# A change to a kernel

A Trainium2 kernel in raw Bass. Each change is traced through the code before it is run; then its result is given, and at the end why.

## The inputs

From the reference program:

~~~python
D_MODEL = 1024
BATCH = 1
SEQ = 512
DEPTH = 2
N_EVEN = (DEPTH + 1) // 2
N_ODD = DEPTH // 2
MEM_LEN = 256
NORM_EPS = 1e-6
MLA_HEADS = 8
MLA_NOPE = 64
MLA_ROPE = 32
MLA_QK = MLA_NOPE + MLA_ROPE
MLA_V = 64
MLA_Q_RANK = 384
MLA_KV_RANK = 256
ROPE_BASE = 10000.0
Q_BLOCK = 128
RW_HEADS = 8
RW_HEAD = 64
RW_DIM = RW_HEADS * RW_HEAD
RW_DECAY_LORA = 64
RW_AAA_LORA = 64
RW_GATE_LORA = 128
RW_LN_EPS = 64e-5
MLA_IN = MLA_Q_RANK + MLA_KV_RANK + MLA_ROPE
RW_IN = 3 * RW_DIM + RW_DECAY_LORA + RW_AAA_LORA + RW_GATE_LORA
EVEN_IN = MLA_IN + RW_IN
EVEN_MIX = MLA_HEADS * MLA_V + RW_DIM
SSM_INNER = 2 * D_MODEL
SSM_HEAD = 64
SSM_HEADS = SSM_INNER // SSM_HEAD
SSM_GROUPS = 4
SSM_STATE = 128
SSM_CONV = 4
SSM_CHUNK = 256
SSM_CONV_DIM = SSM_INNER + 2 * SSM_GROUPS * SSM_STATE
ODD_IN = SSM_INNER + SSM_CONV_DIM + SSM_HEADS
X_HEADS = 4
X_HEAD = 128
X_DIM = X_HEADS * X_HEAD
FFN_HIDDEN = -((-8 * D_MODEL) // (3 * 256)) * 256
CHUNK = 64
HEAD_DIM = 64
H_SPARSE = 8
def setup_inputs(seed=0):
    out = dict(first_inputs(seed))
    for name, value in second_inputs(seed + 1).items():
        if name != "x":
            out[name + "_2"] = value
    return out
def setup_inputs(seed=0):
    import zlib
    import numpy as np
    out = dict(_drawn_inputs(seed))
    spreads = {}
    factors = {'mla_q_norm': 6.497,
     'mla_kv_norm': 4.877,
     'mla_q_hnorm': 6.539,
     'mla_k_hnorm': 7.034,
     'rw_a0': 2.773,
     'rw_ln_b': 4.328,
     'ssm_conv_b': 2.854,
     'xa_norm_x': 6.011,
     'xa_norm_mem': 4.43,
     'xa_q_hnorm': 6.008,
     'xa_k_hnorm': 6.376,
     'mod_b_2': 4.435,
     'norm1_g_2': 7.006,
     'norm2_g_2': 5.481,
     'forget_bias_2': 2.905,
     'conv_b_2': 8.0,
     'final_g_2': 2.729}
    for name, (base, spread) in spreads.items():
        noise = np.random.default_rng([zlib.crc32(name.encode()), seed]).standard_normal(out[name].shape)
        drawn = base * np.exp(spread * noise) if base else spread * noise
        out[name] = jnp.asarray(drawn.astype(out[name].dtype))
    for name, factor in factors.items():
        out[name] = (out[name] * factor).astype(out[name].dtype)
    return out
~~~

## The kernel

This version passes the check below. Parts that the changes do not touch are left out, as marked.

~~~python
from contextlib import ExitStack
import numpy as np
import concourse.bass as bass
from concourse import mybir
F32 = mybir.dt.float32
F32R = mybir.dt.float32r
I32 = mybir.dt.int32
ALU = mybir.AluOpType
ACT = mybir.ActivationFunctionType
AX = mybir.AxisListType.X
ds = bass.ds
P = 128
S = 512
ST = S // P
D = 1024
DT = D // P
EPS = 1e-6
NEG = -1e30
MEM = 256
MT = MEM // P
# ... lines 21 to 30 left out
X_H, X_HD = 4, 128
# ... lines 32 to 39 left out
A_X, A_H, A_RING = 0, 4096, 8192
A_CONST = A_RING + 2 * SLOT
A_WORK = A_CONST + 5760
# ... lines 43 to 48 left out
    def __init__(self, W, widths, col0=0, pair=0, tokens=0, parts=None):
        self.KT = W.shape[0] // P
        self.view = W.rearrange("(t p) n -> p t n", p=P)
        self.widths, self.tokens = list(widths), tokens
        self.parts = []
        at = col0
# ... lines 55 to 66 left out
    def __init__(self, job, c, t0, n, slot):
        self.job, self.c, self.t0, self.n, self.slot = job, c, t0, n, slot
class Link:
    def __init__(self, eng, sem):
        self.eng, self.sem, self.base, self.n = eng, sem, 0, 0
# ... lines 72 to 74 left out
    def mark(self, ins):
        self.n += 1
        ins.then_inc(self.sem, 1)
# ... lines 78 to 84 left out
        work = nc.sbuf_base
# ... lines 86 to 88 left out
        self.W = ctx.enter_context(nc.sbuf_tensor("work", [P, A_END - A_WORK], F32))
        assert nc.sbuf_base == work + 4 * (A_END - A_WORK)
        self.PS = ctx.enter_context(nc.psum_tensor("banks", [P, 8, 512], F32))
# ... lines 92 to 95 left out
        self.X = self.view(A_X, 8, 512)
        self.H = self.view(A_H, 8, 512)
        self.const_at = A_CONST
        self.cols = {}
        self.plan = []
        self.at = 0
# ... lines 102 to 145 left out
        self.plan = plan
# ... lines 147 to 156 left out
    def keep_busy(self, pe, bank, n):
        for _ in range(n):
            pe.matmul(self.PS[:, bank, 0:P], self.ident, self.ones, start=True, stop=True)
# ... lines 160 to 163 left out
    def __init__(self, k):
        self.k = k
    def __enter__(self):
        k = self.k
        self.free = list(k.pools[k.parity])
# ... lines 169 to 178 left out
    def signals(self, n):
        out, self.free = self.free[:n], self.free[n:]
        return out if n > 1 else out[0]
class Stream:
    def __init__(self, k, jobs, halves_at, opening=(), beside=None, closing=(), idle_first=3):
        self.idle_first = idle_first
        self.k, self.jobs, self.opening, self.beside, self.closing = k, jobs, opening, beside, closing
        self.halves = k.split_view(halves_at, SLOTS, 2, SLICE)
        self.slices, self.chunks, tiles = [], [], 0
# ... lines 188 to 194 left out
        first = jobs[0][0].slice0
# ... lines 196 to 266 left out
    def walk(self, ahead, side, rate, beside=iter(())):
# ... lines 268 to 295 left out
        for work in (*pending, beside, *(side(part, None, None) for part in self.closing)):
# ... lines 297 to 304 left out
        link = Link(dve, self.step)
# ... lines 306 to 339 left out
class Finish:
    flush, rate, after = None, 2, None
    def of(self, stream, job):
        self.stream, self.job = stream, job
    def signals(self, st):
        self.freed = st.signals(1)
    def ready(self, pe, c, t):
        if self.after and c == 0:
            self.after.await_high(pe, t)
# ... lines 349 to 351 left out
    def begin(self, act):
        pass
    def await_free(self, eng, c):
        eng.wait_ge(self.freed, c + 1)
    def tensor(self, pe, c, t):
        pass
    def tensor_end(self, pe):
        pass
    def scalar(self, act, q, c):
        yield from ()
# ... lines 362 to 376 stand in the diff
            yield from self.side.scalar(act, c)
# ... lines 378 to 388 left out
    def __init__(self, T, src, hi, lo, after=None):
        self.T, self.src, self.hi, self.lo, self.after = T, src, hi, lo, after
    def signals(self, st):
        self.rounded, self.halved = st.signals(2)
    def tensor(self, pe):
        pass
# ... lines 395 to 409 left out
class Rms:
    def __init__(self, k, T, src, gain, halves, squares_at, n_squares, rows_at, tmp, n_tmp, dim, shift=None):
        self.k, self.T, self.src, self.gain, self.shift, self.turn = k, T, src, gain, shift, 0
        self.split = halves is not None
        if self.split:
            self.hi, self.lo = halves
        self.dim, self.tmp, self.n_tmp = dim, tmp, n_tmp
        self.sq, self.n_squares = k.view(squares_at, n_squares, S), n_squares
        small = k.view(rows_at, 3, ST)
        self.mean, self.root, self.t = small[:, 0, :], small[:, 1, :], small[:, 2, :]
        self.n_folded, self.n_sums = 0, T
    def fold_first(self, n):
        self.n_folded, self.n_sums = n, self.T - n + 1
    def signals(self, st):
        (self.squared, self.summed, self.averaged, self.rooted, self.inverted, self.spread, self.scaled, self.rounded,
         self.halved, self.folded) = st.signals(10)
# ... lines 426 to 447 left out
        total = self.square_at(0)
# ... lines 449 to 452 left out
    def sum_folded(self, pe, bank):
        pe.wait_ge(self.folded, (self.turn + 1) * (self.n_folded - 1))
        self.add_up(pe, 0, bank, True, self.n_folded == self.T)
    def add_up(self, pe, t, bank, first, last):
        self.bank = bank
# ... lines 458 to 463 left out
        self.rows = bank
# ... lines 465 to 472 left out
    def round(self, act, t):
        act.wait_ge(self.scaled, self.tiles(t + 1))
        src = self.tmp(t % self.n_tmp)
# ... lines 476 to 480 left out
    def rest(self, dve, t):
        dve.wait_ge(self.rounded, self.tiles(t + 1))
        src = self.tmp(t % self.n_tmp)
        if self.shift is None:
            ins = dve.tensor_tensor(self.lo(t), src, self.hi(t), ALU.subtract)
        else:
            ins = dve.scalar_tensor_tensor(out=self.lo(t), in0=src, scalar=self.shift(t), in1=self.hi(t), op0=ALU.add,
                                           op1=ALU.subtract)
        ins.then_inc(self.halved, 1)
    def finish_scalar(self, act, steps=1):
        self.root_of(act)
        for _ in range(steps):
# ... lines 493 to 496 left out
    def roots(self, dve, link):
        dve.wait_ge(self.summed, (self.turn + 1) * self.n_sums)
        sums = self.bank.rearrange("p (t n) -> p t n", n=P)[:, :, 0]
        dve.tensor_scalar(self.mean, sums, 1.0 / self.dim, EPS, ALU.mult, ALU.add).then_inc(self.averaged, 1)
        dve.wait_ge(self.rooted, self.turn + 1)
        inverse_root(dve, link, self.mean, self.root, self.t, self.inverted)
    def finish_vector(self, dve, link):
# ... lines 504 to 507 left out
    def scale(self, dve):
        for t in range(self.T + 1):
            if t < self.T:
                if self.split and t >= self.n_tmp:
                    dve.wait_ge(self.halved, self.tiles(t - self.n_tmp + 1))
                dve.scalar_tensor_tensor(out=self.tmp(t % self.n_tmp), in0=self.src(t), scalar=self.gain(t), in1=self.rows,
                                         op0=ALU.mult, op1=ALU.mult).then_inc(self.scaled, 1)
            if t >= 1 and self.split:
                self.rest(dve, t - 1)
            yield
    def await_high(self, eng, t):
# ... lines 519 to 524 stand in the diff
    def signals(self, st):
        self.rms.signals(st)
    def tensor(self, pe):
        self.rms.k.keep_busy(pe, 6, 8)
# ... lines 529 to 532 left out
    def vector(self, dve, link, q, c):
        yield from self.rms.scale(dve)
    def more(self, block):
        pass
class AddToX(Finish):
# ... lines 538 to 545 stand in the diff
        self.added = st.signals(1)
        if self.rms:
            self.rms.signals(st)
    def first(self, c):
        return sum(self.job.tiles(i) for i in range(c))
    def await_free(self, eng, c):
        eng.wait_ge(self.added, self.first(c + 1))
        if self.rms and not self.rms_later and c == len(self.job.widths) - 1:
            eng.wait_ge(self.rms.scaled, self.rms.T)
        if self.rider and c == 0:
            self.rider.await_added(eng, self.RIDES)
    def sums_bank(self):
        assert self.job.tiles(1) < 4
        return self.k.PS[:, (self.stream.first_chunk(self.job) + 1) % 2 * 4 + 3, :]
    def tensor(self, pe, c, t):
        if self.ahead and c == 0 and t == 5:
            self.ahead.multiply(pe, len(self.ahead.job.widths) - 1)
# ... lines 563 to 580 stand in the diff
                act.wait_ge(self.added, self.first(c) + j + 1)
                self.rms.square(act, self.first(c) + j)
# ... lines 583 to 587 left out
    def vector(self, dve, link, q, c):
        for j in range(self.job.tiles(c)):
            self.stream.await_tile(dve, q, j)
            x, bank = self.k.X[:, self.first(c) + j, :], self.stream.bank(q, j)
            if self.gate is None:
                ins = dve.tensor_tensor(x, bank, x, ALU.add)
            else:
                ins = dve.scalar_tensor_tensor(out=x, in0=bank, scalar=self.gate(self.first(c) + j), in1=x, op0=ALU.mult,
                                               op1=ALU.add)
# ... lines 597 to 603 stand in the diff
            yield from self.rider.vector(dve, link, self.RIDES, self.k.PS[:, q % 2 * 4, :])
        if self.rms and c == len(self.job.widths) - 1:
            yield from self.rms.finish_vector(dve, link)
class Rider:
    STEPS = DT + 3
    HALF = DT // 2
    def __init__(self, k, l, slot_at, sum_at):
        cc, bc = k.cols["c_2"], k.cols[f"mod_b_2{l}"]
        self.k, self.out, self.bias, self.x = k, k.mod[l], k.par[:, bc:bc + 48], k.par[:, cc:cc + DT]
        self.slot, self.sum = k.view(slot_at, DT, 512), k.view(sum_at, 512)
        self.W = k.dram["mod_w_2"][l].rearrange("(t p) n -> p t n", p=P)
    def signals(self, st):
        self.first_loaded, self.second_loaded, self.first_used, self.summed, self.made, self.added = st.signals(6)
    def load(self, act, i, half):
        rows = slice(half * self.HALF, (half + 1) * self.HALF)
        act.dma_start(self.slot[:, rows, :], self.W[:, rows, i * 512:(i + 1) * 512]).then_inc(
# ... lines 620 to 629 left out
    def vector(self, dve, link, i, bank):
        for t in range(DT):
# ... lines 632 to 634 left out
            else:
# ... lines 636 to 638 left out
                ins = dve.scalar_tensor_tensor(out=self.sum, in0=self.slot[:, t, :], scalar=self.x[:, t:t + 1],
# ... lines 640 to 662 left out
    def __init__(self, G, forget, attend, index):
        self.index = index
        self.G, self.forget, self.attend = G, forget, attend
    def of(self, stream, job):
        super().of(stream, job)
        self.attend.gates = self
    def first(self, c):
        return sum(self.job.tiles(i) for i in range(c))
# ... lines 671 to 688 left out
    def vector(self, dve, link, q, c):
        yield from ()
class Forget:
    LOW = 32
    def __init__(self, k, T, l, at, rows_at, pick_at):
        self.k, self.T, self.bias = k, T, k.bc[f"forget_bias{l}"].unsqueeze(1).to_broadcast([P, ST, 8])
        self.a, self.b = k.view(at, ST, 8), k.view(at + 32, ST, 8)
        self.sums = k.view(at + 64, ST, P)
        self.rows, self.pick = k.split_view(rows_at, S), k.split_view(pick_at, 8)
    def signals(self, st):
        self.step, self.ready, self.bent, self.summed, self.staged, self.turned, self.rounded, self.done = st.signals(8)
    def tensor(self, pe):
        pass
# ... lines 702 to 716 left out
        self.link = link = Link(dve, self.step)
# ... lines 718 to 731 left out
        for first in (0, self.LOW):
# ... lines 733 to 741 left out
    def round(self, act):
        act.wait_ge(self.turned, 1)
        act.activation(self.rows, self.turn_bank, ACT.Copy).then_inc(self.rounded, 1)
    def rest(self, dve):
        dve.wait_ge(self.rounded, 1)
        low = slice(self.LOW, self.LOW + 8)
# ... lines 748 to 751 left out
    def __init__(self, q, k, v, mask, keys, forget=None, number=0):
        self.q, self.k, self.v, self.mask, self.keys, self.forget, self.number = q, k, v, mask, keys, forget, number
class Attend:
    QB, KB, SB, TB, OB = 2, 3, (6, 7), (0, 1), (4, 5)
    def __init__(self, k, heads, scale, work_at, hi, lo, dk, dv, key_tiles, ready, masked=False, idle_first=0):
        self.idle_first = idle_first
        self.k, self.heads, self.scale, self.hi, self.lo, self.ready = k, heads, scale, hi, lo, ready
        self.dk, self.dv, self.key_tiles, self.masked = dk, dv, key_tiles, masked
        self.per, self.units, self.all_keys = P // dv, len(heads) * ST, key_tiles(ST - 1)
        n, take = self.all_keys * P, Region(k, work_at)
        self.qT, self.kT = [take(S) for _ in range(2)], [take(n) for _ in range(2)]
        self.prob, self.probT = ([take(n) for _ in range(2)] for _ in range(2))
        self.sm = [take(n) for _ in range(2)] if masked else None
        self.out_tiles = [take(ST, P) for _ in range(2)]
        self.top, self.total, self.inv = take(8), take(8), take(8)
        self.end = take.at
    def signals(self, st):
        (self.q_turned, self.q_ready, self.k_turned, self.k_ready, self.scored, self.peaked, self.exped, self.p_turned,
         self.p_taken, self.mixed, self.out_done, self.o_turned, self.o_rounded, self.o_ready, self.step) = st.signals(15)
# ... lines 771 to 776 left out
    def keys(self, u):
        return self.key_tiles(u % ST) * P
    def new_keys(self, h):
        return h == 0 or self.heads[h].keys != self.heads[h - 1].keys
    def bank(self, n):
        return self.k.PS[:, n, :]
# ... lines 783 to 806 left out
    def scores(self, pe, u):
        h, t = divmod(u, ST)
        n, keys = self.keys(u), self.heads[h].keys
# ... lines 810 to 815 left out
    def turn_p(self, pe, u):
# ... lines 817 to 822 left out
        m.then_inc(self.p_turned, 1)
    def mix(self, pe, u):
# ... lines 825 to 837 left out
            m = pe.transpose(self.bank(self.KB)[:, t * P:(t + 1) * P], self.out_tiles[p % 2][:, t, :], self.k.ident)
        m.then_inc(self.o_turned, 1)
# ... lines 840 to 854 stand in the diff
                self.turn_q(pe, h + 1)
                if self.new_keys(h + 1):
                    self.turn_k(pe, h + 1)
            if u + 2 < self.units:
                self.scores(pe, u + 2)
# ... lines 860 to 870 left out
    def take_q(self, act, h):
        act.wait_ge(self.q_turned, h + 1)
        if h >= 2:
            act.wait_ge(self.scored, (h - 1) * ST)
        act.activation(self.qT[h % 2][0:self.dk, :], self.bank(self.QB)[0:self.dk, :], ACT.Copy,
                       scale=-self.scale).then_inc(self.q_ready, 1)
    def take_k(self, act, h):
        n, keys = self.all_keys * P, self.heads[h].keys
# ... lines 879 to 883 left out
    def exps(self, act, u):
# ... lines 885 to 888 left out
        src = self.sm[u % 2] if self.masked else self.bank(self.SB[u % 2])
        act.activation(self.prob[u % 2][:, 0:n], src[:, 0:n], ACT.Exp, bias=self.top[:, u % 8:u % 8 + 1],
                       scale=-1.0, accum_out=self.total[:, u % 8:u % 8 + 1]).then_inc(self.exped, 1)
# ... lines 892 to 900 left out
    def begin_scalar(self, act):
        self.take_q(act, 0)
        self.take_k(act, 0)
# ... lines 904 to 908 left out
        H = len(self.heads)
# ... lines 910 to 926 left out
    def peak(self, dve, u):
        n, top = self.keys(u), self.top[:, u % 8:u % 8 + 1]
# ... lines 929 to 931 left out
        scores = self.bank(self.SB[u % 2])[:, 0:n]
# ... lines 933 to 937 left out
        ins.then_inc(self.peaked, 1)
    def invert(self, dve, link, u):
        dve.wait_ge(self.exped, u + 1)
# ... lines 941 to 951 left out
    def rest_o(self, dve, p):
# ... lines 953 to 963 stand in the diff
                self.invert(dve, link, u - 1)
            if u + 2 < self.units:
                self.peak(dve, u + 2)
# ... lines 967 to 973 left out
                self.rest_o(dve, self.turned_o(u - 1))
# ... lines 975 to 981 stand in the diff
        self.k, self.heads, self.scale, self.hi, self.lo, self.aside = k, heads, scale, hi, lo, aside
        self.dk = self.dv = HD
        self.key_tiles, self.masked, self.per = (lambda t: t + 1), True, 2
        self.units = len(heads) * ST
        tiles = [k.split_view(at, S) for at in split_at]
        self.qs, self.kh, self.kl = tiles[0:2], tiles[2:4], tiles[4:6]
        take = Region(k, work_at)
        self.sm, self.prob, self.probT = ([take(S) for _ in range(2)] for _ in range(3))
        few = Region(k, few_at)
        self.top, self.total, self.inv = few(8), few(8), few(8)
        self.out_tiles, (self.q_twice, self.k_twice) = out_tiles, twice
    def signals(self, st):
        super().signals(st)
        self.q_rounded, self.k_rounded, self.q_staged, self.k_staged = st.signals(4)
# ... lines 996 to 1035 left out
    def scores(self, pe, u):
        h, t = divmod(u, ST)
        head, n = self.heads[h], self.keys(u)
        if t == 0:
            pe.wait_ge(self.q_ready, h + 1)
# ... lines 1041 to 1044 left out
        bank, q = self.bank(self.SB[u % 2])[:, 0:n], slice(t * P, (t + 1) * P)
        pe.matmul(bank, self.qs[h % 2][:, q], self.kh[head.keys % 2][:, 0:n], start=True, stop=False)
        if head.forget:
            forget = head.forget
            pe.matmul(bank, forget.pick[:, head.number:head.number + 1].to_broadcast([P, P]),
                      forget.rows[:, 0:n], start=False, stop=False)
        pe.matmul(bank, self.qs[h % 2][:, q], self.kl[head.keys % 2][:, 0:n], start=False, stop=True).then_inc(
# ... lines 1052 to 1057 stand in the diff
        yield
    def take_q(self, act, h):
        act.wait_ge(self.q_turned, h + 1)
        if h >= 2:
            act.wait_ge(self.scored, (h - 1) * ST)
        act.activation(self.qs[h % 2], self.bank(self.QB), ACT.Copy, scale=-self.scale).then_inc(self.q_rounded, 1)
        if h * ST == self.ASIDE + ST:
            self.aside.round(act)
    def take_k(self, act, h):
        keys = self.heads[h].keys
        act.wait_ge(self.k_turned, keys + 1)
        if h >= 2:
            act.wait_ge(self.scored, (h - 1) * ST)
        act.activation(self.kh[keys % 2], self.bank(self.KB), ACT.Copy).then_inc(self.k_rounded, 1)
    def rest_q(self, dve, h):
        dve.wait_ge(self.q_rounded, h + 1)
        low = slice(HD, P)
# ... lines 1075 to 1079 left out
        keys = self.heads[h].keys
        dve.wait_ge(self.k_rounded, keys + 1)
        dve.tensor_tensor(self.kl[keys % 2], self.bank(self.KB), self.kh[keys % 2], ALU.subtract).then_inc(self.k_ready, 1)
class Gated(Finish):
    def __init__(self, k, hid_hi, hid_lo, sg_at, rider, rider0, after=None, flush=None):
        self.k, self.hi, self.lo, self.after, self.flush = k, hid_hi, hid_lo, after, flush
# ... lines 1086 to 1088 left out
        self.bent, self.gated, self.made, self.rounded, self.halved = st.signals(5)
        if self.rider0 == 0:
            self.rider.signals(st)
    def begin(self, act):
# ... lines 1093 to 1095 left out
    def await_free(self, eng, c):
        self.rider.await_added(eng, self.rider0 + c)
# ... lines 1098 to 1103 left out
    def tensor(self, pe, c, t):
        if c >= 1 and t == self.job.KT - 3:
            self.multiply(pe, c - 1)
# ... lines 1107 to 1139 left out
    def __init__(self, k, l, tile0, hid_hi, hid_lo, cv_at, sg_at, after=None, flush=None):
        self.k, self.l, self.tile0, self.hi, self.lo, self.after, self.flush = k, l, tile0, hid_hi, hid_lo, after, flush
        self.cv, self.sg = k.view(cv_at, 4, S), k.view(sg_at, 2, S)
    def signals(self, st):
        self.begun, self.tapped, self.bent, self.made, self.rounded, self.halved = st.signals(6)
    def await_free(self, eng, c):
        eng.wait_ge(self.tapped, 4 * c + 4)
# ... lines 1147 to 1202 left out
class Mixed(Finish):
    def __init__(self, k, xbc, sg_at, after=None, flush=None, tile0=0, before=None):
        self.tile0, self.before = tile0, before
        self.k, self.xbc, self.sg, self.after, self.flush = k, xbc, k.view(sg_at, 4, S), after, flush
    def signals(self, st):
        self.begun, self.tapped, self.bent, self.made = st.signals(4)
# ... lines 1209 to 1213 left out
    def await_free(self, eng, c):
        eng.wait_ge(self.tapped, 4 * c + 4)
    def scalar(self, act, q, c):
        for j in range(4):
# ... lines 1218 to 1220 left out
            act.activation(self.xbc[:, at, :], self.stream.bank(q, j), ACT.Identity, bias=col(self.k, "ssm_conv_b", at),
                           scale=col(self.k, "ssm_conv_w3", at)).then_inc(self.begun, 1)
# ... lines 1223 to 1233 left out
    def vector(self, dve, link, q, c):
        for lag in range(1, 4):
            for j in range(4):
# ... lines 1237 to 1241 left out
                ins = dve.scalar_tensor_tensor(out=v, in0=self.stream.bank(q, j)[:, 0:S - lag],
# ... lines 1243 to 1251 left out
        for j in range(4):
            n = 4 * c + j
            dve.wait_ge(self.bent, n + 1)
            at = self.tile0 + n
            dve.tensor_tensor(self.xbc[:, at, :], self.xbc[:, at, :], self.sg[:, j, :], ALU.mult).then_inc(self.made, 1)
# ... lines 1257 to 1263 stand in the diff
        self.bent, self.gated, self.made = st.signals(3)
        self.norms[0].signals(st)
        for turn, norm in enumerate(self.norms):
            norm.fold_first(norm.T)
            norm.follow(self.norms[0], turn)
    def await_free(self, eng, c):
        eng.wait_ge(self.gated, 4 * c + 4)
        eng.wait_ge(self.norms[c].scaled, 4 * c + 4)
    def own_bank(self, c, j):
        return self.k.PS[:, (self.stream.first_chunk(self.job) + c) % 2 * 4 + j, :]
    def beside(self, pe, c, t):
# ... lines 1275 to 1279 left out
    def tensor(self, pe, c, t):
        if c >= 1:
            self.beside(pe, c - 1, t)
# ... lines 1283 to 1321 left out
    def __init__(self, G, after=None, flush=None):
        self.G, self.after, self.flush = G, after, flush
    def signals(self, st):
        self.gated = st.signals(1)
    def await_free(self, eng, c):
        eng.wait_ge(self.gated, 4 * c + 4)
# ... lines 1328 to 1335 left out
    def __init__(self, G, first, hi, lo, after=None, flush=None):
        self.G, self.first, self.hi, self.lo, self.after, self.flush = G, first, hi, lo, after, flush
    def signals(self, st):
        self.gated, self.made, self.rounded, self.halved = st.signals(4)
    def await_free(self, eng, c):
        eng.wait_ge(self.gated, 4 * c + 4)
# ... lines 1342 to 1376 left out
def inverse_root(dve, link, v, r, t, done=None):
    link(dve.reciprocal(r, r))
    refine_root(dve, link, v, r, t, done)
# ... lines 1380 to 1683 left out
    def __init__(self, k, at=A_WORK):
        self.k, self.at = k, at
# ... lines 1686 to 1690 left out
    def __init__(self, k, places):
        self.k, self.places, self.half = k, list(places), None
# ... lines 1693 to 1701 left out
class MemHalves:
# ... lines 1703 to 1707 left out
    def signals(self, st):
        self.scaled, self.rounded, self.halved = st.signals(3)
    def more(self, block):
        pass
    def scalar(self, act, q, c):
        for _ in range(self.idle):
            yield
        for t in range(DT):
            act.wait_ge(self.scaled, t + 1)
            act.activation(self.hi(t), self.tmp[:, t % 3, :], ACT.Copy).then_inc(self.rounded, 1)
            yield
    def vector(self, dve, link, q, c):
        for _ in range(self.idle):
            yield
        for t in range(DT + 1):
            if t < DT:
                if t >= 3:
                    dve.wait_ge(self.halved, t - 2)
                dve.tensor_scalar(self.tmp[:, t % 3, :], self.k.memT[:, t, :], col(self.k, f"xa_norm_mem{self.l}", t), None,
                                  ALU.mult).then_inc(self.scaled, 1)
            if t >= 1:
                dve.wait_ge(self.rounded, t)
                dve.tensor_tensor(self.lo(t - 1), self.tmp[:, (t - 1) % 3, :], self.hi(t - 1),
                                  ALU.subtract).then_inc(self.halved, 1)
            yield
    def await_high(self, eng, t):
        eng.wait_ge(self.rounded, t + 1)
# ... lines 1735 to 1741 stand in the diff
        self.mean, self.tmp = tmp[:, tiles * H:2 * tiles * H], tmp[:, 0:tiles * H]
        self.dk, self.gain, self.shape = dk, gain, [P, tiles, H, dk]
    def signals(self, st):
        self.averaged, self.rooted, self.normed = st.signals(3)
    def scalar(self, act, c):
        for _ in range(5):
            yield
        act.wait_ge(self.averaged, 1)
        act.activation(self.r, self.mean, ACT.Sqrt).then_inc(self.rooted, 1)
# ... lines 1751 to 1756 stand in the diff
        dve.tensor_scalar(self.mean, self.r, 1.0 / self.dk, EPS, ALU.mult, ALU.add).then_inc(self.averaged, 1)
        yield
        dve.wait_ge(self.rooted, 1)
        inverse_root(dve, link, self.mean, self.r, self.tmp)
        link(dve.tensor_tensor(self.v, self.v, self.rv.unsqueeze(3).to_broadcast(self.shape), ALU.mult))
# ... lines 1762 to 1792 stand in the diff
           opening=[opening], beside=mem, closing=[attend], idle_first=0 if l == 0 else 6).run()
    rms = x_norm(k, lambda t: col(k, f"ffn_norm{l}", t), split_tiles(k, A_WORK, A_H), at=HID_AT + 8 * S)
    if l == 0:
        rms_next = x_norm(k, lambda t: col(k, "od_norm", t), odd_halves(k), dst=k.H)
        xbc = k.view(A_WORK, XBC // P, S)
        h = rms_next.hi, rms_next.lo
        dt, tmp, cum = odd_steps(k)
# ... lines 1800 to 1809 left out
HALVES_AT = A_WORK + 25472
HID_AT = A_WORK + 8 * S
SG_AT = A_WORK + 17280
SCRATCH_AT = SG_AT + 4 * S
# ... lines 1814 to 1820 left out
def x_norm(k, gain, halves, shift=None, at=SCRATCH_AT, dst=None, n_squares=4):
    if dst is None:
        spare = k.view(at + (n_squares + 3) * S, 3, S)
        tmp, n_tmp = (lambda i: spare[:, i, :]), 3
    else:
        tmp, n_tmp = (lambda i: dst[:, i, :]), DT
# ... lines 1827 to 1863 left out
def even(k, plan):
# ... lines 1865 to 1880 left out
    queries = Queries(q, squares, latents, q_norm)
# ... lines 1882 to 1887 left out
    def ready(pe):
        pe.wait_ge(prep.normed, 2)
        shifted.await_free(pe, 1)
    o_hi, o_lo = split_tiles(k, W(38), W(42), 4)
    attend = Attend(k, heads, QK ** -0.5, W(48), o_hi, o_lo, QK, V_MLA, lambda t: t + 1, ready, masked=True, idle_first=44)
# ... lines 1893 to 1896 left out
    Stream(k, [(plan["ev_rv"], ShiftedBeside(k, p, [[0, 1, 2, 3], [8, 9, 10, 11]], prep), *h)], W(52), opening=[prep.first],
           beside=prep).run()
# ... lines 1899 to 1904 left out
    recurrence(k, prep.kk, prep.a, p[:, 4:8, :], p[:, 0:4, :], p[:, 8:12, :], prep.lam, y, places, both)
    r_hi, r_lo = split_tiles(k, W(4), W(8), 4)
    out = (lambda t: o_hi(t) if t < 4 else r_hi(t - 4)), (lambda t: o_lo(t) if t < 4 else r_lo(t - 4))
    cross_attention(k, plan, 0, "ev_out", out, RwkvOut(k, y, p[:, 8:12, :], prep.bonus, prep.g, r_hi, r_lo), W(46), W(32),
                    W(35), A_WORK + 26880, W(51), A_H)
class Latents(Finish):
    def __init__(self, k, c, rope, k_rope, after, q_norm, kv_norm, memory):
        self.k, self.c, self.rope, self.k_rope, self.after, self.memory = k, c, rope, k_rope, after, memory
        self.q_norm, self.kv_norm = q_norm, kv_norm
# ... lines 1914 to 1917 left out
    def await_free(self, eng, c):
        eng.wait_ge(self.freed, c + 1)
        if c == 1:
            eng.wait_ge(self.kv_norm.scaled, 2)
            eng.wait_ge(self.rope_ready, 1)
    def tensor(self, pe, c, t):
# ... lines 1924 to 1927 left out
        if c == 1 and t == 2:
            pe.wait_ge(self.memory.scaled, DT // 2)
# ... lines 1930 to 1972 left out
    def __init__(self, q, squares, latents, after):
        self.q, self.squares, self.latents, self.after = q, squares, latents, after
    def signals(self, st):
        self.squared = st.signals(1)
    def await_free(self, eng, c):
        eng.wait_ge(self.squared, 4 * c + 4)
# ... lines 1979 to 1990 left out
    def vector(self, dve, link, q, c):
        yield from ()
# ... lines 1993 to 1997 left out
    def signals(self, st):
        self.taken, self.squared = st.signals(2)
    def await_free(self, eng, c):
        eng.wait_ge(self.taken, 4 * c + 4)
# ... lines 2002 to 2016 left out
    def vector(self, dve, link, q, c):
        yield from ()
# ... lines 2019 to 2028 left out
    def signals(self, st):
        self.turned, self.squared, self.summed, self.averaged, self.rooted, self.laid, self.spread, self.scaled = st.signals(8)
# ... lines 2031 to 2100 left out
    def signals(self, st):
        self.memory.signals(st)
        self.rope_spread, self.reduced, self.averaged, self.logged, self.rooted, self.normed = st.signals(6)
# ... lines 2104 to 2154 left out
    def __init__(self, k, p, tiles, bend=False):
        self.k, self.p, self.tiles, self.bend = k, p, tiles, bend
    def signals(self, st):
        self.begun, self.shifted = st.signals(2)
    def first(self, c):
        return sum(len(tiles) for tiles in self.tiles[:c])
    def await_free(self, eng, c):
        eng.wait_ge(self.shifted, self.first(c + 1))
# ... lines 2163 to 2185 left out
    def tensor(self, pe, c, t):
        self.prep.tensor(pe, c, t)
# ... lines 2188 to 2193 left out
        def __init__(self, prep):
            self.prep = prep
        def signals(self, st):
            pass
        def more(self, block):
            pass
        def tensor(self, pe):
            pass
        def vector(self, dve, link, q, c):
            yield from ()
        def scalar(self, act, q, c):
            yield from self.prep.directions(act)
# ... lines 2206 to 2386 left out
    def signals(self, st):
        (self.summed, self.centered, self.squared, self.var_summed, self.averaged, self.logged, self.rooted, self.refined,
         self.bonus_spread, self.bonus_used, self.spread, self.ready, self.rounded, self.halved) = st.signals(14)
# ... lines 2390 to 2393 left out
    def bank(self, t):
        return self.k.PS[:, (5, 6, 7, 4)[t], :]
    def tensor(self, pe):
        for t in range(RT):
            pe.matmul(self.bank(t), self.k.headones, self.y[:, t, :], start=True, stop=True).then_inc(self.summed, 1)
# ... lines 2399 to 2737 left out
            def bank(i):
                return PS[:, i, :].rearrange("p (q n) -> p q n", n=P)
# ... lines 2740 to 2787 left out
            def bank(i, n=P):
                return PS[:, i, :].rearrange("p (q n) -> p q n", n=P)[:, :, 0:n]
# ... lines 2790 to 2928 left out
class Steps(Finish):
# ... lines 2930 to 2933 left out
    def signals(self, st):
        self.freed, self.begun, self.bent = st.signals(3)
# ... lines 2936 to 2943 left out
    def vector(self, dve, link, q, c):
# ... lines 2945 to 2963 left out
        low, rounded = self.low, self.rounded
# ... lines 2965 to 2986 left out
def odd(k, plan):
# ... lines 2988 to 2990 left out
    halves = odd_halves(k)
    split = Halves(DT, lambda t: k.H[:, t, :], *halves)
    his, lo = [k.split_view(at, 8, S) for at in (A_H, W(40))], k.split_view(A_WORK, INNER // P, S)
    y = (lambda t: his[t // 8][:, t % 8, :]), (lambda t: lo[:, t, :])
    def norm(g):
        return Rms(k, 4, lambda t: xbc[:, 4 * g + t, :], lambda t: col(k, "ssm_gnorm", 4 * g + t),
                   (lambda t: y[0](4 * g + t), lambda t: y[1](4 * g + t)), W(20), 4, W(48), lambda t: xbc[:, 4 * g + t, :], 4,
                   INNER // GROUPS)
    gated = SiluNormed(k, xbc, W(16), [norm(g) for g in range(GROUPS)], after=split)
    cross_attention(k, plan, 1, "od_out", y, split, W(24), W(48), W(28), W(50), W(58), W(32),
                    ahead=[(plan["od_z"], gated, *halves)], after=gated)
def state_space(k):
    nc, PS = k.nc, k.PS
    W = at_tile
# ... lines 3005 to 3020 left out
    dt_tok, cum_tok, end = (small[:, i, :] for i in range(3))
# ... lines 3022 to 3318 left out
    def __init__(self, k, T, at):
        self.k, self.T, self.at = k, T, at
    def signals(self, st):
        pass
    def scalar(self, act, c):
        yield from ()
# ... lines 3325 to 3388 left out
    def signals(self, st):
        self.doubled, self.turned, self.k_up, self.q_up, self.scored, self.bent, self.added, self.ready = st.signals(8)
    def more(self, block):
        pass
    def bank(self, n):
        return self.k.PS[:, self.BANK[n % len(self.BANK)], :]
# ... lines 3395 to 3401 left out
    def tensor(self, pe):
        pass
# ... lines 3404 to 3468 left out
    def __init__(self, index):
        self.index = index
    def signals(self, st):
        pass
    def more(self, block):
        pass
    def tensor(self, pe):
        pass
    def scalar(self, act, q, c):
        yield from ()
    def vector(self, dve, link, q, c):
        self.index.begin(dve)
        yield
class TopKeys:
    TAKEN = -3e38
    def __init__(self, score, eight, forget):
        self.score, self.eight, self.forget = score, eight, forget
    def signals(self, st):
        pass
    def more(self, block):
        pass
    def scalar(self, act, q, c):
        yield from ()
# ... lines 3492 to 3537 left out
    def signals(self, st):
        self.turned, self.taken, self.stored = st.signals(3)
# ... lines 3540 to 3545 left out
    def bank(self, f):
        return self.k.PS[:, (self.add.stream.first_chunk(self.add.job) + 1) % 2 * 4 + f % 3, :]
# ... lines 3548 to 3566 left out
    def vector(self, dve, link, q, c):
        yield from ()
# ... lines 3569 to 3581 left out
~~~

## The check

Each version is built for the chip and then run in the instruction-level simulator with its race detector on. The run must end, and the outputs must be finite and agree with the reference within bounds. A version can fail by a data race, a semaphore race, a deadlock, NaN or inf, wrong values, a read of memory that it has not written, or a refusal by the build. The simulator fills memory that was never written with NaN and refuses most reads of bytes that still belong to an earlier tile.

## Change 1, to the kernel above

~~~diff
--- before.py
+++ after.py
@@ -362,15 +362,15 @@
     def more(self, block):
         pass
 class Take(Finish):
-    def __init__(self, dst, after=None, flush=None, side=None, spreads=None):
-        self.dst, self.after, self.flush, self.side, self.spreads = dst, after, flush, side, spreads
+    def __init__(self, dst, after=None, flush=None, side=None, beside=None):
+        self.dst, self.after, self.flush, self.side, self.beside = dst, after, flush, side, beside
     def signals(self, st):
         self.freed = st.signals(1)
         if self.side:
             self.side.signals(st)
     def tensor(self, pe, c, t):
-        if self.spreads and t == 2:
-            self.spreads.spread_roots(pe, self.spreads.bank)
+        if self.beside:
+            self.beside.beside(pe, t)
     def scalar(self, act, q, c):
         yield
         if self.side:
@@ -519,6 +519,32 @@
         eng.wait_ge(self.rounded, self.tiles(t + 1))
     def await_half(self, eng, t):
         eng.wait_ge(self.halved, self.tiles(t + 1))
+class RowsLater(Rms):
+    BESIDE = 3
+    def __init__(self, k, T, src, gain, halves, squares_at, n_squares, rest_at, tmp, n_tmp, dim, heads_dim):
+        super().__init__(k, T, src, gain, halves, squares_at, n_squares, rest_at, tmp, n_tmp, dim)
+        self.rest_of_mean, self.heads_dim = k.view(rest_at, ST), heads_dim
+    def beside(self, pe, t):
+        if t == self.BESIDE:
+            self.sum_folded(pe, self.sums_bank)
+    def finish_scalar(self, act, steps=1):
+        for t in range(self.T):
+            self.round(act, t)
+            yield
+    def finish_vector(self, dve, link):
+        for t in range(self.T + 1):
+            if t < self.T:
+                if t >= self.n_tmp:
+                    dve.wait_ge(self.halved, t - self.n_tmp + 1)
+                dve.tensor_scalar(self.tmp(t % self.n_tmp), self.src(t), self.gain(t), None, ALU.mult).then_inc(self.scaled, 1)
+            if t >= 1:
+                self.rest(dve, t - 1)
+            yield
+        dve.wait_ge(self.summed, 1)
+        sums = self.bank.rearrange("p (t n) -> p t n", n=P)[:, :, 0]
+        link(dve.tensor_scalar(self.rest_of_mean, sums, EPS * self.heads_dim / self.dim, EPS * EPS * self.heads_dim, ALU.mult,
+                               ALU.add))
+        yield
 class NormRest:
     def __init__(self, rms):
         self.rms = rms
@@ -538,8 +564,9 @@
     RIDES = 6
     FOLDED = 6
     def __init__(self, k, rms=None, gate=None, after=None, flush=None, ahead=None, rider=None, rms_later=False):
+        self.folded = rms.T if rms_later else self.FOLDED
         if rms:
-            rms.fold_first(self.FOLDED)
+            rms.fold_first(self.folded)
         self.k, self.rms, self.gate, self.after, self.flush, self.rms_later = k, rms, gate, after, flush, rms_later
         self.ahead, self.rider = ahead, rider
     def signals(self, st):
@@ -563,18 +590,19 @@
         if self.rider and c == 1 and t == self.job.KT - 3:
             self.rider.multiply(pe, self.RIDES, self.k.PS[:, self.stream.first_chunk(self.job) % 2 * 4, :])
     def tensor_end(self, pe):
-        if self.rms:
+        if self.rms_later:
+            self.rms.sums_bank = self.sums_bank()
+        elif self.rms:
             q2 = self.stream.first_chunk(self.job) + 2
             free = q2 % 2 * 4 + 2
             assert self.job.tiles(2) <= 2
             self.rms.sum_folded(pe, self.sums_bank())
             self.k.keep_busy(pe, free, 2)
-            for t in range(self.FOLDED, self.rms.T):
+            for t in range(self.folded, self.rms.T):
                 self.rms.sum(pe, t, self.sums_bank())
-            if not self.rms_later:
-                self.k.keep_busy(pe, free, 7)
-                self.rms.spread_roots(pe, self.k.PS[:, q2 % 2 * 4 + 3, :])
-                self.k.keep_busy(pe, free, 8)
+            self.k.keep_busy(pe, free, 6)
+            self.rms.spread_roots(pe, self.k.PS[:, q2 % 2 * 4 + 3, :])
+            self.k.keep_busy(pe, free, 8)
     def scalar(self, act, q, c):
         for j in range(self.job.tiles(c)):
             if self.rms:
@@ -597,7 +625,7 @@
             ins.then_inc(self.added, 1)
             yield
         if self.rms:
-            for t in range(max(self.first(c), 1), min(self.first(c + 1), self.FOLDED)):
+            for t in range(max(self.first(c), 1), min(self.first(c + 1), self.folded)):
                 self.rms.fold(dve, t)
                 yield
         if self.rider and c == 0:
@@ -840,15 +868,17 @@
     def begin(self, pe):
         self.turn_q(pe, 0)
         self.turn_k(pe, 0)
+    def first_scores(self, pe):
+        self.scores(pe, 0)
+        self.scores(pe, 1)
     def tensor(self, pe):
         self.k.keep_busy(pe, self.SB[0], self.idle_first)
         self.ready(pe)
         self.begin(pe)
+        self.first_scores(pe)
         self.go_on(pe)
     def go_on(self, pe):
         H = len(self.heads)
-        self.scores(pe, 0)
-        self.scores(pe, 1)
         for u in range(self.units):
             h, t = divmod(u, ST)
             if t == 0 and h + 1 < H:
@@ -953,11 +983,15 @@
         dve.wait_ge(self.o_rounded, p + 1)
         dve.tensor_tensor(self.lo(p), self.bank(self.KB), self.hi(p), ALU.subtract).then_inc(self.o_ready, 1)
     def vector(self, dve, _link, q, c):
-        H, link = len(self.heads), Link(dve, self.step)
+        link = Link(dve, self.step)
         self.rest_q(dve, 0)
         self.rest_k(dve, 0)
         self.peak(dve, 0)
         self.peak(dve, 1)
+        self.go_on_vector(dve, link)
+        yield
+    def go_on_vector(self, dve, link):
+        H = len(self.heads)
         for u in range(self.units):
             h, t = divmod(u, ST)
             if u >= 1:
@@ -975,7 +1009,6 @@
         self.invert(dve, link, self.units - 1)
         self.out(dve, link, self.units - 1)
         self.rest_o(dve, H // self.per - 1)
-        yield
 class StackedHeads(Attend):
     ASIDE = 16
     def __init__(self, k, heads, scale, split_at, work_at, few_at, out_tiles, twice, hi, lo, aside):
@@ -1052,6 +1085,7 @@
             self.scored, 1)
     def tensor(self, pe):
         self.gates.await_free(pe, len(self.gates.job.widths) - 1)
+        self.first_scores(pe)
         self.go_on(pe)
     def scalar(self, act, q, c):
         self.go_on_scalar(act)
@@ -1257,7 +1291,7 @@
             if j % 2:
                 yield
 class SiluNormed(Finish):
-    SUM, SPREAD = 4, 6
+    SUM, SPREAD = 4, 5
     def __init__(self, k, y, sg_at, norms, after=None, flush=None):
         self.k, self.y, self.sg, self.norms, self.after, self.flush = k, y, k.view(sg_at, 4, S), norms, after, flush
     def signals(self, st):
@@ -1735,7 +1769,8 @@
     def await_half(self, eng, t):
         eng.wait_ge(self.halved, t + 1)
 class HeadsNormed:
-    def __init__(self, src, H, dk, gain, tiles, tmp, r):
+    def __init__(self, src, H, dk, gain, times, tiles, tmp, r):
+        self.times = times
         self.v = src.rearrange("p t (h d) -> p t h d", d=dk)
         self.tv = tmp.rearrange("p (t h d) -> p t h d", h=H, d=dk)
         self.r, self.rv = r, r.rearrange("p (t h) -> p t h", h=H)
@@ -1751,6 +1786,7 @@
         yield
     def vector(self, dve, link, c, taken):
         dve.wait_ge(taken, c + 1)
+        link.mark(dve.tensor_tensor(self.gain, self.gain, self.times, ALU.mult))
         link(dve.tensor_tensor(self.tv, self.v, self.v, ALU.mult))
         yield
         link(dve.tensor_reduce(self.rv, self.tv, AX, ALU.add))
@@ -1762,31 +1798,117 @@
         yield
         dve.tensor_tensor(self.v, self.v, self.gain.unsqueeze(1).unsqueeze(1).to_broadcast(self.shape),
                           ALU.mult).then_inc(self.normed, 1)
+        yield
+class QueryRoots:
+    def __init__(self, src, H, dk, rows, tmp, r):
+        n = ST * H
+        self.v = src.rearrange("p t (h d) -> p t h d", d=dk)
+        self.tv = tmp.rearrange("p (t h d) -> p t h d", h=H, d=dk)
+        self.r, self.rv = r, r.rearrange("p (t h) -> p t h", h=H)
+        self.sum, self.tmp = tmp[:, n:2 * n], tmp[:, 0:n]
+        self.rest, self.shape = rows.rest_of_mean, [P, ST, H]
+    def signals(self, st):
+        self.summed, self.rooted = st.signals(2)
+    def scalar(self, act, c):
+        for _ in range(8):
+            yield
+        self.attend.begin_scalar(act)
+        yield
+        act.wait_ge(self.summed, 1)
+        act.activation(self.r, self.sum, ACT.Sqrt).then_inc(self.rooted, 1)
+        yield
+    def vector(self, dve, link, c, taken):
+        dve.wait_ge(taken, c + 1)
+        link(dve.tensor_tensor(self.tv, self.v, self.v, ALU.mult))
+        yield
+        link(dve.tensor_reduce(self.rv, self.tv, AX, ALU.add))
+        sum_ = self.sum.rearrange("p (t h) -> p t h", t=ST)
+        dve.tensor_tensor(sum_, self.rv, self.rest.unsqueeze(2).to_broadcast(self.shape), ALU.add).then_inc(self.summed, 1)
+        yield
+        dve.wait_ge(self.rooted, 1)
+        inverse_root(dve, link, self.sum, self.r, self.tmp)
+        yield
+        self.attend.peak(dve, 0)
+        self.attend.peak(dve, 1)
+        yield
+class CrossAttend(Attend):
+    TURN, SCORE = 3, 5
+    def __init__(self, *args):
+        super().__init__(*args)
+        take = Region(self.k, self.end)
+        self.raw = take(8)
+    def signals(self, st):
+        super().signals(st)
+        self.low = st.signals(1)
+    def uses(self, queries, keys, values, roots):
+        self.take_queries, self.normed_keys, self.take_values, self.roots = queries, keys, values, roots
+        roots.attend = self
+    def root(self, u):
+        h, t = divmod(u, ST)
+        at = t * len(self.heads) + h
+        return self.roots.r[:, at:at + 1]
+    def beside(self, pe, t):
+        if t == self.TURN:
+            self.take_queries.await_free(pe, 0)
+            pe.wait_ge(self.normed_keys.normed, 1)
+            self.begin(pe)
+        if t == self.SCORE:
+            self.first_scores(pe)
+    def tensor(self, pe):
+        self.go_on(pe)
+    def mix(self, pe, u):
+        if u == 0:
+            self.take_values.await_free(pe, 0)
+        super().mix(pe, u)
+    def take_q(self, act, h):
+        act.wait_ge(self.q_turned, h + 1)
+        if h >= 2:
+            act.wait_ge(self.scored, (h - 1) * ST)
+        act.activation(self.qT[h % 2][0:self.dk, :], self.bank(self.QB)[0:self.dk, :], ACT.Copy).then_inc(self.q_ready, 1)
+    def scalar(self, act, q, c):
+        self.go_on_scalar(act)
+        yield
+    def exps(self, act, u):
+        n = self.keys(u)
+        act.wait_ge(self.peaked, u + 1)
+        if u >= 2:
+            act.wait_ge(self.p_turned, u - 1)
+        act.activation(self.prob[u % 2][:, 0:n], self.bank(self.SB[u % 2])[:, 0:n], ACT.Exp, bias=self.top[:, u % 8:u % 8 + 1],
+                       scale=self.root(u), accum_out=self.total[:, u % 8:u % 8 + 1]).then_inc(self.exped, 1)
+    def peak(self, dve, u):
+        n, raw, top = self.keys(u), self.raw[:, u % 8:u % 8 + 1], self.top[:, u % 8:u % 8 + 1]
+        dve.wait_ge(self.scored, u + 1)
+        if u >= 2:
+            dve.wait_ge(self.exped, u - 1)
+        dve.tensor_reduce(raw, self.bank(self.SB[u % 2])[:, 0:n], AX, ALU.max).then_inc(self.low, 1)
+        dve.wait_ge(self.low, u + 1)
+        dve.tensor_scalar(top, raw, self.root(u), -1.0, ALU.mult, ALU.mult).then_inc(self.peaked, 1)
+    def vector(self, dve, _link, q, c):
+        self.go_on_vector(dve, Link(dve, self.step))
         yield
 O_HALVES_AT = A_WORK + 8 * S
 def cross_attention(k, plan, l, name, out_halves, opening, squares_at, rows_at, spare_at, halves_at, mem_at, mem_halves_at,
                     ahead=(), after=None):
     h = split_tiles(k, A_WORK, A_WORK + DT * S)
     spare = k.view(spare_at, 3, S)
-    rms = Rms(k, DT, lambda t: k.X[:, t, :], lambda t: col(k, f"xa_norm_x{l}", t), h, squares_at, 4, rows_at,
-              lambda i: spare[:, i, :], 3, D)
+    rms = RowsLater(k, DT, lambda t: k.X[:, t, :], lambda t: col(k, f"xa_norm_x{l}", t), h, squares_at, 4, rows_at + 16,
+                    lambda i: spare[:, i, :], 3, D, X_HD)
     take = Region(k, A_WORK + 16 * S)
     q, kv = take(ST, 512), take(MT, 1024)
     mem_hi, mem_lo = (k.split_view(mem_halves_at + i * DT * MEM, DT, MEM) for i in range(2))
     mem = MemHalves(k, l, sum(len(job.widths) * job.KT for job, *_ in ahead), mem_at, lambda t: mem_hi[:, t, :], lambda t: mem_lo[:, t, :])
     tmp, r = k.view(squares_at, 4 * S), k.view(rows_at, 16)
-    normed_k = HeadsNormed(kv[:, :, 0:512], X_H, X_HD, k.bc[f"xa_k_hnorm{l}"], MT, tmp[:, 0:2 * S], r[:, 0:8])
-    normed_q = HeadsNormed(q, X_H, X_HD, k.bc[f"xa_q_hnorm{l}"], ST, tmp, r)
-    take_k = Take(lambda c, j: kv[:, j, 0:512], after=mem, side=normed_k, spreads=rms)
-    take_q = Take(lambda c, j: q[:, j, :], after=rms, flush=0, side=normed_q)
-    take_v = Take(lambda c, j: kv[:, j, 512:1024])
+    normed_k = HeadsNormed(kv[:, :, 0:512], X_H, X_HD, k.bc[f"xa_k_hnorm{l}"], k.bc[f"xa_q_hnorm{l}"], MT, tmp[:, 0:2 * S],
+                           r[:, 0:8])
+    roots = QueryRoots(q, X_H, X_HD, rms, tmp, r)
+    take_k = Take(lambda c, j: kv[:, j, 0:512], after=mem, side=normed_k, beside=rms)
+    take_q = Take(lambda c, j: q[:, j, :], after=rms, flush=0, side=roots)
     o_halves = split_tiles(k, O_HALVES_AT, O_HALVES_AT + 4 * S, 4)
     heads = [Head(q[:, :, n * X_HD:(n + 1) * X_HD], kv[:, :, n * X_HD:(n + 1) * X_HD],
                   lambda c, n=n: kv[:, c, 512 + n * X_HD:512 + (n + 1) * X_HD], None, n) for n in range(X_H)]
-    def ready(pe):
-        pe.wait_ge(normed_q.normed, 1)
-        take_v.await_free(pe, 0)
-    attend = Attend(k, heads, X_HD ** -0.5, A_WORK + 24 * S, *o_halves, X_HD, X_HD, lambda t: MT, ready, idle_first=20)
+    attend = CrossAttend(k, heads, 1.0, A_WORK + 24 * S, *o_halves, X_HD, X_HD, lambda t: MT, None)
+    take_v = Take(lambda c, j: kv[:, j, 512:1024], beside=attend)
+    attend.uses(take_q, normed_k, take_v, roots)
     Stream(k, [*ahead, (plan[name], AddToX(k, rms=rms, after=after or opening, rms_later=True),
                         *out_halves), (plan[f"xk{l}"], take_k, mem.hi, mem.lo),
                (plan[f"xq{l}"], take_q, *h), (plan[f"xv{l}"], take_v, mem.hi, mem.lo)], halves_at,
~~~

### Trace

1. The hunks, in order.
   - `Take`: `spreads` becomes `beside`, called at every `t`.
   - New `RowsLater`: scaling without rows, folded sum at `t == 3`, small result in `rest_of_mean`.
   - `AddToX`: folds all `rms.T` = 8 tiles when `rms_later`. `tensor_end` then only stores a bank. The non-later branch has 6 idle matmuls instead of 7.
   - `Attend`: `first_scores` leaves `go_on`; `go_on_vector` is split out. `StackedHeads` calls `first_scores` itself.
   - `SiluNormed.SPREAD`: 6 to 5.
   - `HeadsNormed`: key gain multiplied in place by the query gain.
   - New `QueryRoots`: square sums and inverse roots of q in `tmp` and `r`.
   - New `CrossAttend`: turns and first scores run beside xv; banks 2, 3, 6, 7, semaphore `low`, column block `raw`.
   - `cross_attention`: rewired; Rms rows move to `rows_at + 16`.

2. Algebra. Is dropping the row scale valid? With raw q, the normalised head times 128^-0.5 is q / sqrt(sum(q²) + 128·eps·(mean(x²) + eps)). `rest_of_mean` is `sums * EPS*heads_dim/dim + EPS*EPS*heads_dim`, which is exactly the second term. The root therefore already carries the attention scale, and `1.0` is passed as scale. `take_q` copies without the minus sign, `peak` takes a max and forms `raw * root * -1`, and `exps` uses `scale=self.root(u)`. The signs agree and the root is positive. `root` reads column `t*4 + h`, which matches `r.rearrange("p (t h) -> p t h", h=H)`. The values close.

3. Folding. `fold_first(8)` gives `n_sums` = 1, and `sum_folded` waits for `folded >= 7`. The fold loops run t = 1..7, which is seven folds, assuming one increment per fold; the body of `fold` and its slot waits are left out. `finish_vector` waits `summed >= 1`, matching `n_sums`. The PE reads the total at xk `t == 3`. `HeadsNormed` overwrites the squares area only after `taken`, which follows the end of xk's matmuls; the Trainium skill states that matmuls start and complete in program order. Closed.

4. Sums bank. The asserts allow three AddToX chunks, q0 to q0+2. The sum uses index 3 of parity q0+1. xk is chunk q0+3 on the same parity, but has two token tiles, at indices 0 and 1. xq is q0+4 with four banks of the other parity. xv is q0+5, again at indices 0 and 1. The attend banks 2, 3, 6 and 7 therefore miss xv's banks in either parity. xq's banks are guarded by `self.take_queries.await_free(pe, 0)`. The sums bank is 3 or 7, and its DVE reader must precede `normed_keys.normed` on the DVE queue. The walk order that settles this is left out; nothing printed contradicts it.

5. In-place gain. `link.mark(...)` writes `self.gain`, and several `link(...)` calls follow before the gain is read. `Link.__call__` is left out; a wait for the running count would cover the marked instruction. `times` has the same width, 128. No fault is shown.

6. Small columns. `r` takes 16 floats at `rows_at`, and Rms takes 3·4 = 12 at `rows_at + 16`: columns 0..15 and 16..27. They are disjoint, so `rest_of_mean` survives `HeadsNormed` writing `r[:, 0:8]`. Closed.

7. Waits between engines around xv. On ACT, `QueryRoots.scalar` yields eight times, then `self.attend.begin_scalar(act)` waits for `q_turned`, which the PE raises at xv `t == 3`. The PE first needs `freed` of xq and `normed` of the keys, both ahead of this in program intent. Could ACT block a weight slice that xv needs for t = 0..3? The interleaving in `walk` is left out, so this stays undecided.

8. Memory touched while the two overlap. `tmp = k.view(squares_at, 4 * S)` is handed to `QueryRoots`. There `tv` covers all 4·S floats, `self.sum` is `tmp[:, 16:32]`, and `self.tmp` is `tmp[:, 0:16]`. Attend's region starts at `A_WORK + 24 * S`, and its first takes are `self.qT = [take(S) ...]` and then `kT` of n = 256 floats each. So qT[0] is at 24S..25S, qT[1] at 25S..26S, kT[0] at 26S..26.5S, kT[1] up to 27S, and prob fills 27S..28S, all relative to A_WORK.

9. Where is `squares_at`? The even call passes `W(46)`, so `tmp` is 46S..50S, clear of attend, which ends near 31S + 32 floats, with rows at 32S. The odd call passes `W(24), W(48), W(28), W(50), W(58), W(32)`; the first is `squares_at`. The definition of `W` is left out, but the layouts fit `W(i)` = A_WORK + i·S: xbc has 24 tiles from A_WORK, y's lo halves have 16 tiles and sg follows at W(16), and memory halves take 32S..40S before `W(40)`. Hence in layer 1 `tmp` is 24S..28S, exactly over qT, kT and prob.

10. Did something keep them apart before? The old `ready` did `pe.wait_ge(normed_q.normed, 1)` before any turn, so `tmp` was dead before ACT could write qT. That wait is removed. The new guard in `beside` is `take_queries.await_free` and `pe.wait_ge(self.normed_keys.normed, 1)`. The latter covers only the key normalisation.

11. Layer 1 by hand, head 0.
   - DVE finishes copying q: `freed` = 1.
   - DVE passes `dve.wait_ge(taken, c + 1)` and writes `self.tv` over 24S..28S, then reads it in `tensor_reduce`, then writes `sum` at 24S+16..24S+31.
   - PE, also past `freed` and with keys normed, turns q and k into banks 2 and 3 and raises `q_turned`.
   - ACT in `begin_scalar` waits `q_turned >= 1` and writes `self.qT[0][0:self.dk, :]` at 24S..25S, then kT[0] at 26S.

   Could the ACT write be ordered after DVE's use? ACT waits for `summed` only after `begin_scalar`: the order in the code is `self.attend.begin_scalar(act)`, `yield`, `act.wait_ge(self.summed, 1)`. PE's wait on `normed` precedes the query roots on DVE. Could the DVE writes be ordered after ACT instead? Before `tv`, DVE waits only for `taken`. Neither direction has a semaphore path. The Trainium skill's overview says that engines run in parallel and unsynchronised access to the same memory is a hazard. This is an SBUF race in layer 1.

12. Timing cannot rescue it. If ACT came late, it would overwrite `sum`, which its own Sqrt reads afterwards and which `inverse_root` reads on DVE. If ACT came early, `tv` and `sum` would spoil qT before `scores` reads it. Every schedule gives both an unordered pair and damaged data.

13. Remaining places. `mix` at u = 0 awaits `take_values`. `spare` at W(28) is last used by the query halves, which must exist before xq multiplies. `StackedHeads.tensor` still issues its first scores before `go_on`. `raw` fits in the gap before 32S. None adds a printed fault.

14. Weighing. The race on 24S..28S in layer 1 between `QueryRoots` on DVE and `take_q` / `take_k` on ACT holds on every schedule. Wrong values would follow from it, but the detector meets the unordered pair first. A block of ACT inside `walk` is only possible and rests on unseen lines. The forecast is a data race.

Verdict before the run: it fails with a data race (chance of passing: 5 in 100).

### Result

The version failed with a data race.

~~~text
RaceCondition: Single-core race (core 0)
WRITE(work) without proper synchronization with prior op READ(work) which is DVE instruction #1493, but this WRITE is only synchronized with DVE instructions through #1491.
Prior Instruction I-15959 : DVE TensorReduce wait:S[stage1_signal3]>=22 out=[dt.float32@work_set+24576:[[31006, 128], [1, 16]]] in=[dt.float32@work_set+12288:[[31006, 128], [128, 16], [1, 128]]] op=AluOpType.add axis=AxisListType.X  update:S[stage1_signal3]++1
Current Instruction I-15501 : ACT Activation wait:S[stage1_signal38]>=1 out=[dt.float32@work_set+12288:[[31006, 128], [1, 512]]] in=[dt.float32@banks_set+1024:[[4096, 128], [1, 512]], 0, 1, 0] func=ActivationFunctionType.Copy  update:S[stage1_signal39]++1
~~~

## Trying a fix

Step 11 found it. The read at 12288 = 24·512 is `tensor_reduce` over `tv` in `QueryRoots`; the 512-column write is `take_q` into `qT[0]`. ACT's wait reaches DVE #1491, not #1493. The roots need scratch outside attend's region: `A_WORK`, where xq's high halves are spent.

~~~diff
--- before.py
+++ after.py
@@ -1901,5 +1901,5 @@
     normed_k = HeadsNormed(kv[:, :, 0:512], X_H, X_HD, k.bc[f"xa_k_hnorm{l}"], k.bc[f"xa_q_hnorm{l}"], MT, tmp[:, 0:2 * S],
                            r[:, 0:8])
-    roots = QueryRoots(q, X_H, X_HD, rms, tmp, r)
+    roots = QueryRoots(q, X_H, X_HD, rms, k.view(A_WORK, 4 * S), r)
     take_k = Take(lambda c, j: kv[:, j, 0:512], after=mem, side=normed_k, beside=rms)
     take_q = Take(lambda c, j: q[:, j, :], after=rms, flush=0, side=roots)
~~~

Scratch now covers 0..4S, inside `h`'s first eight tiles. `dve.wait_ge(taken, c + 1)` puts its first write after xq's products; `q` starts at 16S, `o_halves` at 8S, attend at 24S. Key scratch stays guarded by `normed`. The main risks are a left-out reader or writer of 0..4S, an incomplete order through `freed`, or a later fault hidden by this one. The printed layout favours a pass. Chance of passing: 80 in 100.

The patched version passed the check.

The pass confirms that `QueryRoots` and attend no longer collide; the patched version was not run on a chip. The patch cures the fault by separating the memory and adds no wait, so the overlap with xv stays. Layer 0 moves too, though its scratch was already clear. That xq's products are done with 0..4S before the roots write there rests on left-out lines behind `freed`, as the forecast allowed.

## Why change 1 failed

The rule is that when one engine writes floats that another engine reads or writes, a semaphore path must order the two accesses. It comes from the message and the Trainium skill's overview, which calls unsynchronised access to the same memory a real hazard. Before the change, `pe.wait_ge(normed_q.normed, 1)` protected the overlap in layer 1. A chip would be harmed too (not run).

The trace in hindsight. The forecast was right. Steps 8 to 11 decided it, and step 10 named the removed wait. Step 9 inferred the meaning of `W(i)` from the layouts; the offset in the message confirms it. Steps 3, 4, 5 and 7 leaned on left-out bodies (`fold`, `walk`, `Link.__call__`). The failure does not settle those. The patched version keeps this order of work and passes the simulator, so ACT in `begin_scalar` did not block xv there. Step 12 is too strong in one point: `scores` for units 0 and 1 waits for nothing in the query roots, so it may read `qT[0]` before `tv` spoils it. The later units of head 0 read the same buffer. No run shows the late or early damage of step 12.

To carry over. When a wait is removed so that one stage can start beside another, compute, for every call site, the float ranges of the buffers that the two can now touch together. Where they overlap and one side writes, find another semaphore path or separate the memory.
